# A change to a kernel

A Trainium2 kernel in raw Bass. Each change is traced through the code before it is run; then its result is given, and at the end why.

## The inputs

From the reference program:

~~~python
D_MODEL = 1024
BATCH = 1
SEQ = 512
DEPTH = 2
DEC_BATCH = 1
DEC_SEQ = 1024
PAST_LEN = 128
HEAD_DIM = 64
GRID_W = 64
Q_BLOCK = 128
ROT_DIM = HEAD_DIM // 4
ROPE_THETA = 500000.0
AXIAL_THETA = 10000.0
A_PATTERNS = ((128, 1), (512, 4), (2048, 16))
A_HEADS_PER_GROUP = 4
A_GROUPS = len(A_PATTERNS)
A_WIDTH = A_GROUPS * A_HEADS_PER_GROUP * HEAD_DIM
A_OUT = A_HEADS_PER_GROUP * HEAD_DIM
B_Q_HEADS = 12
B_KV_HEADS = 4
B_Q_WIDTH = B_Q_HEADS * HEAD_DIM
B_KV_WIDTH = B_KV_HEADS * HEAD_DIM
AB_IN = 3 * A_WIDTH + B_Q_WIDTH + 2 * B_KV_WIDTH
AB_OUT = A_OUT + B_Q_WIDTH
C_Q_HEADS = 16
C_KV_HEADS = 4
C_RADIUS = 128
C_Q_WIDTH = C_Q_HEADS * HEAD_DIM
C_KV_WIDTH = C_KV_HEADS * HEAD_DIM
C_IN = C_Q_WIDTH + 2 * C_KV_WIDTH
N_EXPERTS = 16
EXPERT_FF = 1024
CAPACITY_FACTOR = 2
N_EVEN = (DEPTH + 1) // 2
N_ODD = DEPTH // 2
NEG_INF = -1e30
EPS = 1e-6
kernel_name = "hybrid_dilated_axial_sink_ec_encoder"
_drawn_inputs = setup_inputs
def setup_inputs(seed: int = 0) -> dict:
    key = jax.random.key(seed)
    ks = jax.random.split(key, 20)
    f32 = jnp.float32
    def nrm(k, shape, scale):
        return jax.random.normal(k, shape, f32) * scale
    def gain(k, shape):
        return 1.0 + 0.05 * jax.random.normal(k, shape, f32)
    return {
        "x_prompt": nrm(ks[0], (BATCH, SEQ, D_MODEL), 1.0),
        "x_sample": nrm(ks[1], (DEC_BATCH, DEC_SEQ, D_MODEL), 1.0),
        "norm_mix": gain(ks[2], (DEPTH, D_MODEL)),
        "norm_ffn": gain(ks[3], (DEPTH, D_MODEL)),
        "w_in_ab": nrm(ks[4], (N_EVEN, D_MODEL, AB_IN), D_MODEL ** -0.5),
        "qn_a": gain(ks[5], (N_EVEN, A_GROUPS, HEAD_DIM)),
        "kn_a": gain(ks[6], (N_EVEN, A_GROUPS, HEAD_DIM)),
        "qn_b": gain(ks[7], (N_EVEN, HEAD_DIM)),
        "kn_b": gain(ks[8], (N_EVEN, HEAD_DIM)),
        "w_out_ab": nrm(ks[9], (N_EVEN, AB_OUT, D_MODEL), AB_OUT ** -0.5),
        "w_in_c": nrm(ks[10], (N_ODD, D_MODEL, C_IN), D_MODEL ** -0.5),
        "qn_c": gain(ks[11], (N_ODD, HEAD_DIM)),
        "kn_c": gain(ks[12], (N_ODD, HEAD_DIM)),
        "sink_c": nrm(ks[13], (N_ODD, C_Q_HEADS), 0.5),
        "w_out_c": nrm(ks[14], (N_ODD, C_Q_WIDTH, D_MODEL), C_Q_WIDTH ** -0.5),
        "w_router": nrm(ks[15], (DEPTH, D_MODEL, N_EXPERTS), D_MODEL ** -0.5),
        "w_gate": nrm(ks[16], (DEPTH, N_EXPERTS, D_MODEL, EXPERT_FF), D_MODEL ** -0.5),
        "w_up": nrm(ks[17], (DEPTH, N_EXPERTS, D_MODEL, EXPERT_FF), D_MODEL ** -0.5),
        "w_down": nrm(ks[18], (DEPTH, N_EXPERTS, EXPERT_FF, D_MODEL), EXPERT_FF ** -0.5),
    }
def setup_inputs(seed=0):
    import zlib
    import numpy as np
    out = dict(_drawn_inputs(seed))
    spreads = {}
    factors = {'norm_mix': 2.91,
     'qn_a': 5.127,
     'kn_a': 5.827,
     'qn_b': 5.88,
     'kn_b': 5.768,
     'qn_c': 5.93,
     'kn_c': 6.644,
     'sink_c': 8.0}
    for name, (base, spread) in spreads.items():
        noise = np.random.default_rng([zlib.crc32(name.encode()), seed]).standard_normal(out[name].shape)
        drawn = base * np.exp(spread * noise) if base else spread * noise
        out[name] = __import__('jax').numpy.asarray(drawn.astype(out[name].dtype))
    for name, factor in factors.items():
        out[name] = (out[name] * factor).astype(out[name].dtype)
    return out
~~~

## The kernel

This version passes the check below. Parts that the changes do not touch are left out, as marked.

~~~python
from contextlib import ExitStack
import numpy as np
import concourse.bass as bass
from concourse import mybir
F32 = mybir.dt.float32
F32R = mybir.dt.float32r
U32 = mybir.dt.uint32
ALU = mybir.AluOpType
ACT = mybir.ActivationFunctionType
AX = mybir.AxisListType
P = 128
SEQ, DEC_SEQ = 512, 1024
TOK = SEQ + DEC_SEQ
NT = TOK // P
PT = SEQ // P
D = 1024
KD = D // P
HD = 64
# ... lines 19 to 22 left out
CAP_P, CAP_S = 2 * SEQ // NE, 2 * DEC_SEQ // NE
CAP = CAP_P + CAP_S
EPS = 1e-6
SCALE = HD ** -0.5
REC = HD + 2
BLK = 4
# ... lines 29 to 31 left out
    tiles = []
# ... lines 33 to 40 left out
def rope_tables():
    part = []
    for kind in ("a1", "a4", "a16"):
        c, s = angles(positions(kind), HD // 4, 500000.0)
        part.append(np.stack([np.concatenate([c, c], -1), np.concatenate([-s, s], -1)], 2))
    part = np.stack(part).transpose(2, 0, 1, 3, 4)
    pos = positions("b")
    cr, sr = angles(pos // 64, HD // 2, 10000.0)
    cc, sc = angles(pos % 64, HD // 2, 10000.0)
    axial = np.stack([np.concatenate([cr, cr, cc, cc], -1), np.concatenate([-sr, sr, -sc, sc], -1)], 2)
    return np.ascontiguousarray(part), np.ascontiguousarray(axial.transpose(1, 0, 2, 3))
MASKS = {"c": (0, 384), "a": (384, 384), "mod4": (768, 128), "mod2": (896, 128)}
def mask_table():
    neg = np.float32(-1e30)
    q, k = np.arange(P)[:, None], np.arange(3 * P)[None] - P
    own = np.arange(P)[None]
# ... lines 57 to 59 left out
class Phase:
    def __init__(self, nc, state):
        self.nc, self.state = nc, state
        self.mem, self.sems, self.names = ExitStack(), ExitStack(), []
        state["n"] += 1
    def sb(self, name, shape, dt=F32):
        return self.mem.enter_context(self.nc.sbuf_tensor(f"{name}_{self.state['n']}", shape, dt))
    def psum(self, name, shape):
        return self.mem.enter_context(self.nc.psum_tensor(f"{name}_{self.state['n']}", shape, F32))
    def sem(self, name):
        s = self.sems.enter_context(self.nc.semaphore(f"{name}_{self.state['n']}"))
        self.names.append(s)
        return s
    def pool_dma_sem(self, name):
        return self.state["kept"].enter_context(self.nc.semaphore(f"{name}_{self.state['n']}"))
# ... lines 75 to 81 left out
        self.state["stack"], self.state["old"] = self.sems, self.names
class Chain:
    def __init__(self, eng, sem, base=0):
        self.eng, self.sem, self.base, self.n = eng, sem, base, 0
    def link(self, ins):
        ins.then_inc(self.sem, 1)
        self.n += 1
        self.eng.wait_ge(self.sem, self.base + self.n)
def wait_alone(eng, sem, value, tally):
    eng.wait_ge(sem, value)
    eng.sem_inc(tally, 1)
def spread(ap, axis, n):
    ap = ap.unsqueeze(axis)
    shape = list(ap.shape)
    shape[axis] = n
    return ap.broadcast_to(shape)
# ... lines 98 to 103 left out
    for _ in range(n):
        pe.matmul(bank, ident, ident, start=True, stop=True)
# ... lines 106 to 136 left out
def token_rows(rows, t, kind):
    g = t >= PT
# ... lines 139 to 145 stand in the diff
    def __init__(self, steps, turns, fresh, have, follows, split_out=()):
        self.have, self.follows, self.split_out = have, follows, split_out
        self.kinds = [st["kind"] for st in steps for _ in range(turns)]
        self.N, self.nq = len(self.kinds), steps[0]["nq"]
        self.total, self.dense = self.N * NT, self.kinds[0] == "b"
        self.units, self.groups = [], []
        for i, kind in enumerate(self.kinds):
# ... lines 153 to 164 left out
        self.norms = [(i, t) for i in range(self.N) if fresh[i] for t in range(NT)]
        self.norm_of = {(i, t): n for n, (i, t) in enumerate(self.norms)}
        self.events = self.dense_order() if self.dense else self.banded_order()
        self.count_batches()
    def unit(self, i, heads, new_group):
        segs = [(h, t) + keys(self.kinds[i], t) for h, t in heads]
# ... lines 171 to 191 left out
        pairs, events, started = self.nq // 2, [], bool(self.norm_of.get((0, 0)) == 0)
# ... lines 193 to 219 left out
    def dense_order(self):
# ... lines 221 to 225 left out
            tiles = [("P", i * NT + t) for t in range(PT + 2 if i == 0 else PT, NT)]
# ... lines 227 to 245 left out
        events = [("N", 0, 0), ("N", 0, 1), ("W", 0), ("W", 1), ("N", 1, 0), ("N", 1, 1), ("W", 2), ("W", 3)]
        turned, since = -1, {}
        def turn_up_to(n):
            nonlocal turned
            while turned < n:
# ... lines 251 to 262 stand in the diff
                if turned + 1 in since and since[turned + 1] >= 1:
# ... lines 264 to 277 stand in the diff
        for u, (_, _, batches, _) in enumerate(self.units):
            for k, blocks in enumerate(batches):
# ... lines 280 to 284 left out
                for s in spots:
                    last_in[s] = m
# ... lines 287 to 293 stand in the diff
                for k in range(len(self.units[e[1]][2])):
                    self.room["R", e[1], k] = len(self.rooms)
# ... lines 296 to 302 stand in the diff
    ph = Phase(nc, state)
    hTh, hTl = hT
    rt, em = roots[:, :, :, 0], roots[:, :, :, 1]
    squaring = name != "a"
    NS = len(steps)
    nq, nkv = steps[0]["nq"], steps[0]["nkv"]
    turns = steps[0]["w"].shape[0] - 1
    nh = nq + nkv
    NC = (nq + 2 * nkv) * HD
    dense, raw_out = name == "b", name == "a"
    KC = 512 if dense else 3 * P
    W = 64 if dense else 16
    S1, R1 = (2, 16) if dense else (1, 8)
    OC = REC if raw_out else HD
    N = turns * NS
    total = N * NT
    KW = KD // WQ
    pairs, single = nq // 2, nq % 2
# ... lines 321 to 327 stand in the diff
    fresh = [(order_of[i - 1] if i else None if name != "a" else 0) != order_of[i] for i in range(N)]
    have = WQ if loaded else 0
    skip = WQ if split else 0
    work = Work(steps, turns, fresh, skip, follow is not None, w_out["split"] if w_out else ())
    units, groups, events, batch0 = work.units, work.groups, work.events, work.batch0
    UT = len(units)
    wh, wl, raw, ident, ring0 = ring["high"], ring["low"], ring["raw"], ring["ident"], ring["first"]
    own = N * WQ
# ... lines 336 to 344 stand in the diff
    ss = ph.sb("ss", [P, 2, nh])
    ms = ph.sb("ms", [P, 2, nh])
# ... lines 347 to 359 stand in the diff
    rden = ph.sb("rden", [P, 4, SG])
    osb = ph.sb("osb", [P, OR, nq, OC])
    if masks is not None:
        MW = masks.shape[1]
        maskf = ph.sb("maskf", [P, MW])
# ... lines 365 to 370 left out
    psS = ph.psum("psS", [P, 2, 1024])
    psT = ph.psum("psT", [P, 2, 512])
    psP = ph.psum("psP", [P, 512])
    psO = ph.psum("psO", [P, 512])
    const_in, ident_in, gn_in = ph.sem("const_in"), ph.sem("ident_in"), ph.sem("gn_in")
    w_in = [ph.sem(f"w_in{x}") for x in range(RING)]
    x_in = [ph.sem(f"x_in{x}") for x in range(XH)]
    x_turned, x_high, x_low = ph.sem("x_turned"), ph.sem("x_high"), ph.sem("x_low")
    x_squared, rt_ready = ph.sem("x_squared"), ph.sem("rt_ready")
    w_high, w_split = ph.sem("w_high"), ph.sem("w_split")
    projected, evacuated, squared = ph.sem("projected"), ph.sem("evacuated"), ph.sem("squared")
    summed, gained, crossed = ph.sem("summed"), ph.sem("gained"), ph.sem("crossed")
    rstd_ready, normed, turned = ph.sem("rstd_ready"), ph.sem("normed"), ph.sem("turned")
    high_out, low_out = ph.sem("high_out"), ph.sem("low_out")
    scored, max_ready, exp_done = ph.sem("scored"), ph.sem("max_ready"), ph.sem("exp_done")
    p_turned, pT_dve, pT_act = ph.sem("p_turned"), ph.sem("pT_dve"), ph.sem("pT_act")
    pv_done, o_done, stored = ph.sem("pv_done"), ph.sem("o_done"), [ph.sem(f"stored{x}") for x in range(OR)]
# ... lines 388 to 395 stand in the diff
    def cols(q):
        return follow["cols"] if q >= own else NC
    def spot_of(q):
        return (ring0 + q) % RING
    def weights(q):
        if q >= own:
# ... lines 402 to 407 stand in the diff
        return slice(p % NT * P, (p % NT + 1) * P)
    def room_of(*key):
        return psT[:, work.room[key] % 2]
    def tile_done(g):
        i, segs = units[groups[g][-1]][0:2]
        return [i * NT + s[1] for s in segs if s[0] == nq - 1] if dense else [i * NT + segs[0][1]]
    with nc.Block() as block:
        @block.sync
        def _(sp):
            halves = 2 * len(work.norms)
            def load_x(x):
                if x >= halves:
                    return
                i, t = work.norms[x // 2]
# ... lines 422 to 428 stand in the diff
                if q >= RING:
                    i, quarter = divmod(q - RING, WQ)
                    sp.wait_ge(projected, 2 * (i * NT + NT - 1) + quarter // 2 + 1)
                sp.dma_start(raw_quarter(q), weights(q)).then_inc(w_in[(q - have) % RING], 16)
            def reorder_roots():
                sp.dma_start(roots_out.rearrange("(t p) x -> p t x", p=P), roots[:, 0]).then_inc(roots_stored, 16)
                sp.wait_ge(roots_stored, 16)
                for s, st in enumerate(steps[1:], 1):
                    for first, n in ((0, SEQ), (SEQ, DEC_SEQ)):
                        stride = STRIDES[st["kind"]][first > 0]
                        rows = roots_out[first:first + n].rearrange("(u p r) x -> p r u x", p=P, r=stride)
                        at = roots[:, s, first // P:(first + n) // P].rearrange("p (r u) x -> p r u x", r=stride)
                        sp.dma_start(at, rows).then_inc(roots_in, 16)
# ... lines 442 to 448 stand in the diff
                    sp.dma_start(sinks[:, :], sink).then_inc(mask_in, 16)
            if name == "b":
                sp.dma_start(ident, identity).then_inc(ident_in, 16)
# ... lines 452 to 475 left out
            for e in events:
                if e[0] == "N" and 2 * e[1] + e[2] >= early:
                    load_x(2 * e[1] + e[2] + XH)
# ... lines 479 to 485 stand in the diff
                        sp.dma_start(steps[s]["out"](turn, t), osb[:, p % OR].rearrange("p h c -> p (h c)"))\
                          .then_inc(stored[p % OR], 16)
# ... lines 488 to 500 left out
        def _(pool):
# ... lines 502 to 513 left out
            def head_roots(p):
                b = p % 2
                s, _, t = place(p)
                wait_alone(pool, evacuated, p + 1, tally)
                if p >= 2:
                    wait_alone(pool, normed, p - 1, tally)
# ... lines 520 to 531 stand in the diff
                                              ALU.mult, ALU.add))
                pool.tensor_tensor(rstd[:, b, :], ms[:, b, :], half[:, :], ALU.pow).then_inc(rstd_ready, 1)
            first = True
            for e in events:
                if squaring and e[0] == "N" and e[2] == 1:
                    token_root(e[1])
# ... lines 538 to 543 stand in the diff
        def _(act):
            def weight_high(q):
                if q < have:
                    act.wait_ge(loaded[q], 16)
                else:
                    act.wait_ge(w_in[(q - have) % RING], 16 * ((q - have) // RING) + 16)
                for k in range(KW):
                    ins = act.mul(wh[:, spot_of(q), k, 0:cols(q)], raw_quarter(q)[:, k], gn[:, q % WQ * KW + k:q % WQ * KW + k + 1])
                ins.then_inc(w_high, 1)
            def x_square(n, h):
# ... lines 554 to 560 stand in the diff
                         room_of("N", n, h).rearrange("p (k c) -> p k c", c=P)).then_inc(x_high, 1)
            def evacuate(p):
                b, (s, _, t) = p % 2, place(p)
                if p >= 2:
                    act.wait_ge(gained, p - 1)
                if squaring:
                    act.wait_ge(rt_ready, work.norm_of[0, t] + 1)
                elif p % (NT * turns) == 0 and s:
# ... lines 569 to 575 stand in the diff
                    act.wait_ge(turned, p - 1)
                act.activation(xn[:, p % 2, 0:nh * HD], xr[:, p % 2, :], ACT.Square).then_inc(squared, 1)
# ... lines 578 to 583 stand in the diff
                    act.copy(qT[0:HD, nq - 1, tile_cols(p)], ps[0:HD, pairs * P:pairs * P + P])
                act.copy(kT[:, :, 0, tile_cols(p)], ps[:, kblk:TC].rearrange("p (h c) -> p h c", c=P)).then_inc(high_out, 1)
            def exponentials(u):
                g = work.group_of[u]
                off = sum(len(units[x][1]) for x in groups[g] if x < u)
                segs = units[u][1]
                act.wait_ge(max_ready, u + 1)
# ... lines 591 to 601 stand in the diff
                ins.then_inc(exp_done, 1)
            def copy_turned(u, k):
                act.wait_ge(p_turned, batch0[u] + k + 1)
# ... lines 605 to 611 stand in the diff
                while given < n:
                    exponentials(given)
                    given += 1
            def squares():
                while to_square:
                    x_square(*to_square.pop(0))
            for e in events:
                if e[0] == "N":
# ... lines 620 to 622 left out
                    if e[1] == 0 and not dense:
                        squares()
# ... lines 625 to 639 stand in the diff
                    if e[2] == 1:
                        evacuate(e[1])
# ... lines 642 to 654 left out
        def _(dve):
# ... lines 656 to 664 left out
            def weight_low(q):
                dve.wait_ge(w_high, q - skip + 1)
                for k in range(KW):
                    ins = dve.scalar_tensor_tensor(wl[:, spot_of(q), k, 0:cols(q)], raw_quarter(q)[:, k],
# ... lines 669 to 674 left out
                dve.tensor_tensor(hTl[:, ks, tc], room_of("N", n, h).rearrange("p (k c) -> p k c", c=P),
                                  hTh[:, ks, tc].bitcast(F32), ALU.subtract).then_inc(x_low, 1)
# ... lines 677 to 683 left out
            def rotate(p):
# ... lines 685 to 694 stand in the diff
                if p >= 2:
# ... lines 696 to 704 left out
            def low(p):
# ... lines 706 to 711 left out
                dve.tensor_tensor(kT[:, :, 1, tc], ps[:, kblk:TC].rearrange("p (h c) -> p h c", c=P),
                                  kT[:, :, 0, tc].bitcast(F32), ALU.subtract).then_inc(low_out, 1)
            def maximum(u):
                g = work.group_of[u]
                i, segs = units[u][0:2]
                ns, w = len(segs), segs[0][3] * P
# ... lines 718 to 732 stand in the diff
                else:
                    h0 = i % turns * nq + segs[0][0]
                    chain.link(dve.scalar_tensor_tensor(nbias[:, r, hs], nmax[:, r, hs], -SCALE, nsink[:, h0:h0 + 2],
                                                        ALU.mult, ALU.min))
                    dve.tensor_tensor(sbias[:, r, hs], nbias[:, r, hs], sinks[:, h0:h0 + 2], ALU.add).then_inc(max_ready, 1)
            def output(g):
# ... lines 739 to 745 left out
                    dd = den2
# ... lines 747 to 756 stand in the diff
                    out = osb[:, p % OR]
                    dve.tensor_copy(out[:, :, 0:HD], o)
# ... lines 759 to 767 stand in the diff
                nonlocal stage
                while stage < x:
                    (total_of, rotate, scale)[stage](tile)
                    stage += 1
            def copies(u):
                for k in range(len(units[u][2])):
                    if not work.by_act(u, k):
                        dve.wait_ge(p_turned, batch0[u] + k + 1)
                        if work.before[u, k] >= 0:
                            dve.wait_ge(pv_done, work.before[u, k] + 1)
                        (slot, at), w = work.spot(u, k), len(units[u][2][k]) * P
                        dve.tensor_copy(pT[:, slot, at:at + w], room_of("R", u, k)[:, 0:w]).then_inc(pT_dve, 1)
# ... lines 780 to 795 stand in the diff
                    if not dense:
                        tile_up_to(3)
                if e[0] == "P" and e[2] == 1:
# ... lines 799 to 802 left out
                    if not dense:
# ... lines 804 to 813 stand in the diff
                    dve.tensor_tensor(ol[:, ks, :], ring["w_out"][:, e[1]], oh[:, ks, :].bitcast(F32), ALU.subtract)
        @block.tensor
        def _(pe):
# ... lines 817 to 822 stand in the diff
                if r >= 2:
                    kind, n, *k = work.rooms[r - 2]
                    if kind == "T":
# ... lines 826 to 831 stand in the diff
                x = 2 * n + h
# ... lines 833 to 839 stand in the diff
                if half == 0 and p:
                    pe.wait_ge(evacuated, p)
# ... lines 842 to 884 left out
            def weigh(g):
# ... lines 886 to 888 left out
                for u in groups[g]:
                    segs = units[u][1]
                    for k, blocks in enumerate(units[u][2]):
                        copied(u, k)
                        slot, at = work.spot(u, k)
                        for x, (c, j) in enumerate(blocks):
                            h, t, k0, nk, mask = segs[c]
                            kv = min(h, nkv - 1)
                            ins = pe.matmul(psO[:, (off + c) * HD:(off + c + 1) * HD],
                                            pT[:, slot, at + x * P:at + (x + 1) * P],
# ... lines 899 to 904 stand in the diff
            for e in events:
# ... lines 906 to 913 left out
                if e[0] == "S":
# ... lines 915 to 922 stand in the diff
AFF_ROWS = 112
# ... lines 924 to 931 left out
    ph = Phase(nc, state)
    aff, best, at = lists
    KW = KD // WQ
    ph.sb("room", [P, 3 * KD * D + 2 * D])
    wraw, ident, wh, wl, ob = ring["w_out"], ring["ident"], ring["out_high"], ring["out_low"], ring["out_rows"]
# ... lines 937 to 942 left out
    xb = ph.sb("xb", [P, 2, D])
# ... lines 944 to 964 left out
    const_in, w_split, high_w = ph.sem("const_in"), ph.sem("w_split"), ph.sem("high_w")
    o_in, x_in = [ph.sem("o_in0"), ph.sem("o_in1")], [ph.sem("x_in0"), ph.sem("x_in1")]
    merge_max, merge_exp, merged = ph.sem("merge_max"), ph.sem("merge_exp"), ph.sem("merged")
    turned, oh_out, ol_out = ph.sem("turned"), ph.sem("oh_out"), ph.sem("ol_out")
    multiplied, y_ready, squared = ph.sem("multiplied"), ph.sem("y_ready"), ph.sem("squared")
# ... lines 970 to 974 left out
    choice_order, tally, gained = ph.sem("choice_order"), ph.sem("tally"), ph.sem("gained")
# ... lines 976 to 983 left out
    tiles = lambda rows: rows.rearrange("(t p) d -> t p d", p=P)
# ... lines 985 to 1275 left out
        self.aff, self.best, self.at = lists
# ... lines 1277 to 1279 left out
        self.ps, self.ident, self.idx, self.gate = ps, ident, idx, gate
        self.order, self.found, self.turned = ph.sem("topk_order"), ph.sem("found"), ph.sem("topk_turned")
        self.chosen = ph.sem("chosen")
    def vector(self, dve):
        best, at, atf, aff = self.best, self.at, self.atf, self.aff
        back, backf, cols, late, n = self.back, self.backf, self.cols, self.late, AFF_ROWS
        first, second = slice(64, 64 + NE), slice(96, 96 + NE)
        chain = Chain(dve, self.order)
# ... lines 1288 to 1309 left out
        for k, rows in enumerate((self.best, self.atf, self.back, self.backf)):
# ... lines 1311 to 1316 left out
    ph = Phase(nc, state)
# ... lines 1318 to 1320 left out
    N = len(chunks)
# ... lines 1322 to 1333 left out
    cs, cp = ph.sb("cs", [P, D]), ph.sb("cp", [CAP_P, D])
# ... lines 1335 to 1350 left out
    pool_order, tally = ph.sem("pool_order"), ph.sem("tally")
# ... lines 1352 to 1620 left out
def encoder(nc, a, stop=99):
# ... lines 1622 to 1631 left out
    with ExitStack() as ctx:
        state = {"n": 0, "old": [], "stack": None, "kept": ctx}
# ... lines 1634 to 1637 left out
        ident = ctx.enter_context(nc.sbuf_tensor("ident", [P, P], F32))
# ... lines 1639 to 1658 left out
        def moe(layer, o_parts, rec, loaded, x_in, follow=()):
# ... lines 1660 to 1683 left out
        with high(1) as wh:
            with nc.sbuf_tensor("hTh1", [P, KD, TOK], F32R) as hTh, nc.sbuf_tensor("hTl1", [P, KD, TOK], F32R) as hTl:
# ... lines 1686 to 1691 left out
def lay_out(i):
# ... lines 1693 to 1706 left out
    def gains(q, k, nq, nkv=1):
        return rows(np.concatenate([q] * nq + [k] * nkv))
    part, axial = rope_tables()
    return {
# ... lines 1711 to 1715 left out
        "gain_ffn_col": np.stack([np.ascontiguousarray(x.reshape(KD, P).T) for x in i["norm_ffn"]]),
        "sink": rows(i["sink_c"][0]), "w_out_ab": i["w_out_ab"][0], "w_out_c": i["w_out_c"][0],
        "w_router": i["w_router"], "w_gate": i["w_gate"], "w_up": i["w_up"], "w_down": i["w_down"],
        "identity": np.eye(P, dtype=np.float32), "masks": mask_table(),
        "rope_a": part, "rope_c": np.ascontiguousarray(part[:, 0:1]), "rope_axial": np.ascontiguousarray(axial[:, None]),
    }
def kernel(**inputs):
    import concourse.bacc as _bacc
    from concourse.bass_utils import run_bass_kernel_spmd as _run
# ... lines 1725 to 1731 left out
~~~

## The check

Each version is built for the chip and then run in the instruction-level simulator with its race detector on. The run must end, and the outputs must be finite and agree with the reference within bounds. A version can fail by a data race, a semaphore race, a deadlock, NaN or inf, wrong values, a read of memory that it has not written, or a refusal by the build. The simulator fills memory that was never written with NaN and refuses most reads of bytes that still belong to an earlier tile.

## Change 1, to the kernel above

~~~diff
--- before.py
+++ after.py
@@ -139,7 +139,7 @@
     stride, first, n, u = STRIDES[kind][g], SEQ * g, (SEQ, DEC_SEQ)[g], t - PT * g
     r, part = divmod(u, n // stride // P)
     return rows[first:first + n].rearrange("(i r) c -> r i c", r=stride)[r, part * P:(part + 1) * P]
-RING, LAG, HELD = 6, 5, 4
+RING, LAG, HELD, SLOTS = 6, 5, 4, 3
 NC_MAX = 6 * HD
 LEAST = -3.0e38
 class Work:
@@ -251,12 +251,15 @@
                 turned += 1
                 events.append(("T", turned))
         for kind, n in plan:
+            if kind == "U" and n:
+                events += [("R", n), ("V", n - 1, 1)]
+            elif kind == "U":
+                events.append(("R", n))
             if kind == "P":
                 turn_up_to(n - 2)
                 events.extend(self.projection(n, self.norm_of.get((0, n + 2)) if n < NT else None))
                 since[n] = 0
             elif kind == "U":
-                events.append(("R", n))
                 if n + 2 < len(self.units):
                     turn_up_to(self.units[n + 2][3])
                     events.append(("S", n + 2))
@@ -264,14 +267,16 @@
                     turn_up_to(turned + 1)
                 for p in since:
                     since[p] += 1
-                events.append(("V", n))
+                if n:
+                    events.append(("O", n - 1))
+                events.append(("V", n, 0))
             else:
                 if kind == "S":
                     turn_up_to(self.units[n][3])
                 events.append((kind, n))
-        return events
+        return events + [("V", len(self.units) - 1, 1), ("O", len(self.units) - 1)]
     def by_act(self, u, k):
-        return k == 0 or (self.dense and u % 2 == 1)
+        return k == 0
     def count_batches(self):
         self.batch0, self.copies, n_act, n_dve = [0], [], 0, 0
         last_in, self.before = {}, {}
@@ -287,7 +292,7 @@
             self.batch0.append(self.batch0[-1] + len(batches))
         self.rooms, self.room = [], {}
         for e in self.events:
-            if e[0] in "TN":
+            if e[0] in "TNO":
                 self.room[e] = len(self.rooms)
                 self.rooms.append(e)
             if e[0] == "R":
@@ -296,7 +301,7 @@
                     self.rooms.append(("R", e[1], k))
     def spot(self, u, k):
         if self.dense:
-            return (self.batch0[u] + k) % 2, 0
+            return (self.batch0[u] + k) % SLOTS, 0
         return u % (self.nq // 2), self.units[u][2][k][0][0] * 3 * P
 def attention_phase(nc, state, name, steps, hT, roots, x_rows, norm_gain, identity, masks, mask0, table, roots_out, sink=None,
                     ring=None, loaded=None, split=False, follow=None, w_out=None):
@@ -321,7 +326,7 @@
     kblk = (pairs + single) * P
     TC = kblk + nkv * P
     OR = 4 if dense else 2
-    XH = {"b": 4, "a": 2, "c": 3}[name]
+    XH = {"b": 3, "a": 2, "c": 3}[name]
     HC = D // 2
     SG = 2 if dense else nq
     order_of = [st["order"] for st in steps for _ in range(turns)]
@@ -336,9 +341,10 @@
     oh, ol = ring["out_high"], ring["out_low"]
     gn = ph.sb("gn", [P, KD])
     gains = ph.sb("gains", [P, NS, nh * HD])
-    rope = ph.sb("rope", [P, NS, NT, 2, W])
+    rope = ph.sb("rope", [P, NT + 1, 3 * R1] if dense else [P, NS, NT, 2, W])
     half = ph.sb("half", [P, nh])
-    xb = ph.sb("xb", [P, XH, HC])
+    if not dense:
+        xb = ph.sb("xb", [P, XH, HC])
     ssx = ph.sb("ssx", [P, 2, 2])
     mx = ph.sb("mx", [P, 2])
     xr = ph.sb("xr", [P, 2, nh * HD])
@@ -347,13 +353,23 @@
     rstd = ph.sb("rstd", [P, 2, nh])
     xg = ph.sb("xg", [P, 2, nh * HD])
     qx = ph.sb("qx", [P, 2, nh, W])
-    qc = ph.sb("qc", [P, nh, W])
+    if not dense:
+        qc = ph.sb("qc", [P, nh, W])
     xn = ph.sb("xn", [P, 2, (nq + 2 * nkv) * HD])
+    qT_at = -(-nc.sbuf_base // 32) * 32
     qT = ph.sb("qT", [P, nq, TOK], F32R)
+    if dense:
+        x_places = [nc.alloc_sbuf_tensor_at(f"xb{x}_{state['n']}", [P, HC], F32, offset=qT_at + 4 * (x * TOK + TOK - HC))
+                    for x in range(XH)]
     kT = ph.sb("kT", [P, nkv, 2, TOK], F32R)
-    V = ph.sb("V", [P, NT, nkv * HD])
+    V = ph.sb("V", [P, NT, 2 * HD], F32R) if dense else ph.sb("V", [P, NT, nkv * HD])
     prob = ph.sb("prob", [P, 2, 2 * KC])
-    pT = ph.sb("pT", [P, 2, BLK * P]) if dense else ph.sb("pT", [P, nq // 2, 2 * KC])
+    if dense:
+        pT = ph.sb("pT", [P, SLOTS, BLK, 2, P], F32R)
+        v32 = ph.sb("v32", [P, 2, HD])
+        oT = ph.sb("oT", [P, 2, 2 * P])
+    else:
+        pT = ph.sb("pT", [P, nq // 2, 2 * KC])
     nmax = ph.sb("nmax", [P, 4, SG])
     nbias = ph.sb("nbias", [P, 4, SG])
     den = ph.sb("den", [P, 4, SG])
@@ -388,8 +404,10 @@
     dve_order, pool_order, sink_ready = ph.sem("dve_order"), ph.sem("pool_order"), ph.sem("sink_ready")
     half_ready, tally = ph.sem("half_ready"), ph.sem("tally")
     out_high = ph.sem("out_high")
+    v_split, o_summed, o_turned = ph.sem("v_split"), ph.sem("o_summed"), ph.sem("o_turned")
+    o_added, rden_ready = ph.sem("o_added"), ph.sem("rden_ready")
     mask_in, roots_stored, roots_in = ph.sem("mask_in"), ph.sem("roots_stored"), ph.sem("roots_in")
-    NCONST, NMASK = 1 + NS, (masks is not None) + (sink is not None)
+    NCONST, NMASK = (4 if dense else 1) + NS, (masks is not None) + (sink is not None)
     def place(p):
         i, t = divmod(p, NT)
         return i // turns, i % turns, t
@@ -402,6 +420,10 @@
             return follow["w"].rearrange("p (q k c) -> q p k c", q=WQ, c=cols(q))[q - own]
         i = q // WQ
         return steps[i // turns]["w"][i % turns].rearrange("p (q k c) -> q p k c", q=WQ, c=NC)[q % WQ]
+    def x_half(x):
+        return x_places[x % XH][:, :] if dense else xb[:, x % XH]
+    def o_half(u, c):
+        return psO[:, c * 2 * P:c * 2 * P + 2 * P] if len(units[u][1]) > 1 else psO[:, u % 2 * 2 * P:u % 2 * 2 * P + 2 * P]
     def raw_quarter(q):
         return raw[:, spot_of(q), :, 0:cols(q)]
     def tile_cols(p):
@@ -422,7 +444,7 @@
                 if x >= XH:
                     sp.wait_ge(x_squared if squaring else x_turned, x - XH + 1)
                 rows = token_rows(x_rows, t, work.kinds[i])
-                sp.dma_start(xb[:, x % XH], rows[:, x % 2 * HC:(x % 2 + 1) * HC]).then_inc(x_in[x % XH], 16)
+                sp.dma_start(x_half(x), rows[:, x % 2 * HC:(x % 2 + 1) * HC]).then_inc(x_in[x % XH], 16)
             def load_w(q):
                 if q >= own + WQ * (follow is not None):
                     return
@@ -442,7 +464,12 @@
             def load_constants():
                 for s, st in enumerate(steps):
                     sp.dma_start(gains[:, s, :], st["gain"]).then_inc(const_in, 16)
-                sp.dma_start(rope[:, :, :, :, :], table).then_inc(const_in, 16)
+                if dense:
+                    for tiles, at, c in ((slice(0, NT), slice(0, NT), 0), (slice(0, 1), slice(NT, NT + 1), 2 * R1)):
+                        sp.dma_start(rope[:, at, 0:R1], table[:, 0, tiles, 0, c:c + R1]).then_inc(const_in, 16)
+                        sp.dma_start(rope[:, at, R1:3 * R1], table[:, 0, tiles, 1, c:c + 2 * R1]).then_inc(const_in, 16)
+                else:
+                    sp.dma_start(rope[:, :, :, :, :], table).then_inc(const_in, 16)
                 if masks is not None:
                     sp.dma_start(maskf[:, :], masks).then_inc(mask_in, 16)
                 if sink is not None:
@@ -479,7 +506,7 @@
                 if e[0] == "P" and e[1] % NT == NT - 1:
                     for quarter in (0, 1):
                         load_w(e[1] // NT * WQ + RING + 2 * e[2] + quarter)
-                if e[0] == "V":
+                if e[0] == ("O" if dense else "V"):
                     for p in tile_done(e[1]):
                         s, turn, t = place(p)
                         sp.wait_ge(o_done, e[1] + 1)
@@ -520,12 +547,19 @@
                 pool.tensor_tensor(xg[:, b, :], xr[:, b, :], gains[:, s, :], ALU.mult).then_inc(gained, 1)
                 pool.wait_ge(gained, p + 1)
                 x = xg[:, b, :].rearrange("p (h c) -> p h c", c=HD)
-                sn = rope[:, s, t, 1, :]
+                if dense:
+                    pool.tensor_tensor(V[:, t, HD:], v32[:, b, :], V[:, t, 0:HD].bitcast(F32), ALU.subtract).then_inc(v_split, 1)
                 for a in range(S1):
                     for f in range(2):
                         c0, c1 = (2 * a + f) * R1, (2 * a + 1 - f) * R1
-                        ins = pool.tensor_tensor(qx[:, b, :, c0:c0 + R1], x[:, :, c1:c1 + R1],
-                                                 spread(sn[:, c0:c0 + R1], 1, nh), ALU.mult)
+                        sn = rope[:, NT if a else t, (1 + f) * R1:(2 + f) * R1] if dense else rope[:, s, t, 1, c0:c0 + R1]
+                        ins = pool.tensor_tensor(qx[:, b, :, c0:c0 + R1], x[:, :, c1:c1 + R1], spread(sn, 1, nh), ALU.mult)
+                if dense:
+                    wait_alone(pool, squared, p + 1, tally)
+                    turned_x = xr[:, b, :].rearrange("p (h c) -> p h c", c=HD)
+                    for c0 in range(0, HD, R1):
+                        cs = rope[:, NT if c0 >= 2 * R1 else t, 0:R1]
+                        ins = pool.tensor_tensor(turned_x[:, :, c0:c0 + R1], x[:, :, c0:c0 + R1], spread(cs, 1, nh), ALU.mult)
                 ins.then_inc(crossed, 1)
                 wait_alone(pool, summed, p + 1, tally)
                 chain.link(pool.tensor_scalar(ms[:, b, :], ss[:, b, :], 1.0 / HD, em[:, steps[s]["order"], t:t + 1],
@@ -538,6 +572,8 @@
                 if e[0] == "P" and e[2] == 1:
                     if first:
                         pool.wait_ge(const_in, 16 * NCONST)
+                        if dense:
+                            chain.link(pool.tensor_scalar(gains[:, 0, 0:nq * HD], gains[:, 0, 0:nq * HD], SCALE, None, ALU.mult))
                         first = False
                     head_roots(e[1])
         @block.scalar
@@ -554,7 +590,7 @@
                 x = 2 * n + h
                 if n >= 2:
                     act.wait_ge(rt_ready, n - 1)
-                act.activation(xb[:, x % XH], xb[:, x % XH], ACT.Square, accum_out=ssx[:, n % 2, h:h + 1]).then_inc(x_squared, 1)
+                act.activation(x_half(x), x_half(x), ACT.Square, accum_out=ssx[:, n % 2, h:h + 1]).then_inc(x_squared, 1)
             def x_high_part(n, h):
                 act.wait_ge(x_turned, 2 * n + h + 1)
                 act.copy(hTh[:, h * KD // 2:(h + 1) * KD // 2, tile_cols(work.norms[n][1])],
@@ -569,7 +605,11 @@
                     act.wait_ge(roots_in, 32 * s)
                 act.wait_ge(projected, 2 * p + 2)
                 act.copy(xr[:, b, :], psP[:, 0:nh * HD])
-                act.mul(V[:, t, :], psP[:, nh * HD:NC], rt[:, steps[s]["order"], t:t + 1]).then_inc(evacuated, 1)
+                if dense:
+                    if p >= 2:
+                        act.wait_ge(v_split, p - 1)
+                    act.mul(v32[:, b, :], psP[:, nh * HD:NC], rt[:, 0, t:t + 1])
+                act.mul(V[:, t, 0:nkv * HD], psP[:, nh * HD:NC], rt[:, steps[s]["order"], t:t + 1]).then_inc(evacuated, 1)
             def square(p):
                 act.wait_ge(evacuated, p + 1)
                 if p >= 2:
@@ -578,6 +618,8 @@
             def high(p):
                 ps = room_of("T", p)
                 act.wait_ge(turned, p + 1)
+                if dense and p == NT - HC // P:
+                    act.wait_ge(x_squared, 2 * len(work.norms))
                 act.copy(qT[:, 0:2 * pairs, tile_cols(p)].rearrange("p (a b) c -> p a b c", b=2),
                          spread(ps[:, 0:pairs * P].rearrange("p (a c) -> p a c", c=P), 2, 2))
                 if single:
@@ -591,11 +633,11 @@
                 if u >= 2:
                     act.wait_ge(p_turned, batch0[u - 1])
                 if g >= 4:
-                    act.wait_ge(o_done, g - 3)
+                    act.wait_ge(rden_ready if dense else o_done, g - 3)
                 for c, (h, t, k0, nk, mask) in enumerate(segs):
                     x = off + c
                     ins = act.activation(prob[:, u % 2, c * KC:c * KC + nk * P], psS[:, u % 2, c * 512:c * 512 + nk * P],
-                                         ACT.Exp, bias=nbias[:, g % 4, x:x + 1], scale=SCALE,
+                                         ACT.Exp, bias=nbias[:, g % 4, x:x + 1], scale=1.0 if dense else SCALE,
                                          accum_out=den[:, g % 4, x:x + 1])
                 if sink is not None and u == groups[g][-1]:
                     ins = act.activation(esink[:, g % 4, :], sbias[:, g % 4, :], ACT.Exp)
@@ -605,7 +647,18 @@
                 if work.before[u, k] >= 0:
                     act.wait_ge(pv_done, work.before[u, k] + 1)
                 (slot, at), w = work.spot(u, k), len(units[u][2][k]) * P
-                act.copy(pT[:, slot, at:at + w], room_of("R", u, k)[:, 0:w]).then_inc(pT_act, 1)
+                if dense:
+                    act.copy(pT[:, slot, :, 0, :], room_of("R", u, k).rearrange("p (x c) -> p x c", c=P)).then_inc(pT_act, 1)
+                else:
+                    act.copy(pT[:, slot, at:at + w], room_of("R", u, k)[:, 0:w]).then_inc(pT_act, 1)
+            def divide(u):
+                segs = units[u][1]
+                act.wait_ge(rden_ready, u + 1)
+                act.wait_ge(o_added, u + 1)
+                for c, (h, t, *_) in enumerate(segs):
+                    out = osb[:, (units[u][0] * NT + t) % OR, h]
+                    ins = act.mul(out, out, rden[:, u % 4, c:c + 1])
+                ins.then_inc(o_done, 1)
             scored_units, given, to_square = 0, 0, []
             def exponentials_up_to(n):
                 nonlocal given
@@ -625,15 +678,19 @@
                 if e[0] == "R":
                     exponentials_up_to(e[1] + 1)
                     for k in range(len(units[e[1]][2])):
-                        if work.by_act(e[1], k):
+                        if dense or work.by_act(e[1], k):
                             copy_turned(e[1], k)
                     exponentials_up_to(scored_units)
                 if e[0] == "S":
                     scored_units = e[1] + 1
                 if e[0] == "T":
+                    if dense:
+                        squares()
                     high(e[1])
                     if not dense:
                         exponentials_up_to(scored_units)
+                if e[0] == "O":
+                    divide(e[1])
                 if e[0] == "P":
                     exponentials_up_to(scored_units - dense)
                     squares()
@@ -685,10 +742,14 @@
                 b = p % 2
                 s, _, t = place(p)
                 x = xg[:, b, :].rearrange("p (h c) -> p h c", c=HD)
-                dve.wait_ge(gained, p + 1)
-                chain.link(dve.tensor_tensor(qc[:, :, :], x[:, :, 0:W], spread(rope[:, s, t, 0, :], 1, nh), ALU.mult))
+                if dense:
+                    part = xr[:, b, :].rearrange("p (h c) -> p h c", c=HD)
+                else:
+                    part = qc[:, :, :]
+                    dve.wait_ge(gained, p + 1)
+                    chain.link(dve.tensor_tensor(part, x[:, :, 0:W], spread(rope[:, s, t, 0, :], 1, nh), ALU.mult))
                 dve.wait_ge(crossed, p + 1)
-                chain.link(dve.tensor_tensor(x[:, :, 0:W], qc[:, :, :], qx[:, b, :, :], ALU.add))
+                chain.link(dve.tensor_tensor(x[:, :, 0:W], part, qx[:, b, :, :], ALU.add))
             def scale(p):
                 b = p % 2
                 dve.wait_ge(rstd_ready, p + 1)
@@ -718,15 +779,15 @@
                 off = sum(len(units[x][1]) for x in groups[g] if x < u)
                 r, hs = g % 4, slice(off, off + ns)
                 dve.wait_ge(scored, u + 1)
-                if masks is None:
-                    ins = dve.tensor_reduce(nmax[:, r, hs], psS[:, u % 2, :].rearrange("p (c k) -> p c k", c=ns)[:, :, 0:w],
-                                            AX.X, ALU.max)
-                else:
-                    at = segs[0][4] - mask0
-                    for c in range(ns):
-                        ps = psS[:, u % 2, c * 512:c * 512 + w]
-                        ins = dve.tensor_tensor_reduce(ps, ps, maskf[:, at:at + w], 1.0, LEAST, ALU.add, ALU.max,
-                                                       nmax[:, r, off + c:off + c + 1])
+                if dense:
+                    dve.tensor_reduce(nbias[:, r, hs], psS[:, u % 2, :].rearrange("p (c k) -> p c k", c=ns)[:, :, 0:w],
+                                      AX.X, ALU.max, negate=True).then_inc(max_ready, 1)
+                    return
+                at = segs[0][4] - mask0
+                for c in range(ns):
+                    ps = psS[:, u % 2, c * 512:c * 512 + w]
+                    ins = dve.tensor_tensor_reduce(ps, ps, maskf[:, at:at + w], 1.0, LEAST, ALU.add, ALU.max,
+                                                   nmax[:, r, off + c:off + c + 1])
                 chain.link(ins)
                 if sink is None:
                     dve.tensor_scalar(nbias[:, r, hs], nmax[:, r, hs], -SCALE, None, ALU.mult).then_inc(max_ready, 1)
@@ -747,10 +808,8 @@
                 if not raw_out:
                     chain.link(dve.reciprocal(rden[:, r, 0:ns], dd[:, r, 0:ns]))
                 p = i * NT + t
-                if h == 0:
-                    for x in range(p, p + (ns if dense else 1)):
-                        if x >= OR:
-                            dve.wait_ge(stored[x % OR], 16 * (x // OR))
+                if p >= OR:
+                    dve.wait_ge(stored[p % OR], 16 * (p // OR))
                 dve.wait_ge(pv_done, batch0[groups[g][-1] + 1])
                 o = psO[:, 0:ns * HD].rearrange("p (n c) -> p n c", c=HD)
                 if raw_out:
@@ -759,9 +818,43 @@
                     dve.tensor_copy(out[:, :, HD], nbias[:, r, :])
                     ins = dve.tensor_copy(out[:, :, HD + 1], den[:, r, :])
                 else:
-                    out = osb[:, p % OR:p % OR + ns, h] if dense else osb[:, p % OR]
+                    out = osb[:, p % OR]
                     ins = dve.tensor_tensor(out, o, spread(rden[:, r, 0:ns], 2, HD), ALU.mult)
                 ins.then_inc(o_done, 1)
+            def turned_low(u, k):
+                slot = work.spot(u, k)[0]
+                dve.wait_ge(pT_act, batch0[u] + k + 1)
+                dve.tensor_tensor(pT[:, slot, :, 1, :], room_of("R", u, k).rearrange("p (x c) -> p x c", c=P),
+                                  pT[:, slot, :, 0, :].bitcast(F32), ALU.subtract).then_inc(pT_dve, 1)
+            def join(u):
+                segs = units[u][1]
+                dve.wait_ge(pv_done, batch0[u] + 2)
+                if u >= 2:
+                    dve.wait_ge(o_turned, u - 1)
+                for c in range(len(segs)):
+                    ins = dve.tensor_reduce(oT[:, u % 2, c * P:(c + 1) * P], o_half(u, c).rearrange("p (f c) -> p c f", f=2),
+                                            AX.X, ALU.add)
+                ins.then_inc(o_summed, 1)
+            def add_halves(u):
+                i, segs = units[u][0:2]
+                ns, (h, t) = len(segs), segs[0][0:2]
+                if u >= 4:
+                    dve.wait_ge(o_done, u - 3)
+                dve.wait_ge(exp_done, u + 1)
+                dve.reciprocal(rden[:, u % 4, 0:ns], den[:, u % 4, 0:ns]).then_inc(rden_ready, 1)
+                p = i * NT + t
+                if h == 0:
+                    for x in range(p, p + ns):
+                        if x >= OR:
+                            dve.wait_ge(stored[x % OR], 16 * (x // OR))
+                dve.wait_ge(o_turned, u + 1)
+                dve.tensor_reduce(osb[:, p % OR:p % OR + ns, h],
+                                  room_of("O", u)[:, 0:ns * P].rearrange("p (n f c) -> p n c f", f=2, c=HD),
+                                  AX.X, ALU.add).then_inc(o_added, 1)
+            waiting = []
+            def maxima():
+                while waiting:
+                    maximum(waiting.pop(0))
             tile, stage = -1, 3
             split_high = [e[1] for e in events if e[0] == "OH"]
             def tile_up_to(x):
@@ -780,16 +873,25 @@
             for e in events:
                 if e[0] == "N":
                     x_low_part(e[1], e[2])
-                if e[0] == "R":
+                if e[0] == "R" and dense:
+                    turned_low(e[1], 0)
+                    if e[1]:
+                        join(e[1] - 1)
+                    turned_low(e[1], 1)
+                    tile_up_to(1)
+                elif e[0] == "R":
                     copies(e[1])
-                    if dense:
-                        tile_up_to(1)
-                if e[0] == "S":
+                if e[0] == "S" and dense and e[1] > 1:
+                    waiting.append(e[1])
+                elif e[0] == "S":
                     if e[1] == 0:
                         mask_constants()
                     maximum(e[1])
-                    if dense:
-                        tile_up_to(2)
+                if e[0] == "O":
+                    if e[1] == UT - 1:
+                        join(e[1])
+                    add_halves(e[1])
+                    tile_up_to(2)
                 if e[0] == "T":
                     tile_up_to(3 if tile == e[1] else 1)
                     low(e[1])
@@ -804,10 +906,11 @@
                         tile_up_to(1)
                 if e[0] == "W":
                     weight_low(e[1])
-                if e[0] == "V":
+                if e[0] == "V" and dense:
+                    maxima()
+                    tile_up_to(3)
+                elif e[0] == "V":
                     output(e[1])
-                    if dense:
-                        tile_up_to(3)
                 if e[0] == "OL":
                     dve.wait_ge(out_high, split_high.index(e[1]) + 1)
                     ks = slice(e[1] * KW, (e[1] + 1) * KW)
@@ -817,6 +920,9 @@
             if name == "b":
                 pe.wait_ge(ident_in, 16)
             def copied(u, k):
+                if dense:
+                    pe.wait_ge(pT_dve, batch0[u] + k + 1)
+                    return
                 pe.wait_ge(pT_act if work.by_act(u, k) else pT_dve, work.copies[batch0[u] + k])
             def room_free(key):
                 r = work.room[key]
@@ -826,6 +932,8 @@
                         pe.wait_ge(low_out, n + 1)
                     elif kind == "N":
                         pe.wait_ge(x_low, 2 * n + k[0] + 1)
+                    elif kind == "O":
+                        pe.wait_ge(o_added, n + 1)
                     else:
                         copied(n, k[0])
             def turn_x(n, h):
@@ -833,7 +941,7 @@
                 pe.wait_ge(x_in[x % XH], 16 * (x // XH) + 16)
                 room_free(("N", n, h))
                 for k in range(KD // 2):
-                    ins = pe.transpose(room_of("N", n, h)[:, k * P:(k + 1) * P], xb[:, x % XH, k * P:(k + 1) * P], ident)
+                    ins = pe.transpose(room_of("N", n, h)[:, k * P:(k + 1) * P], x_half(x)[:, k * P:(k + 1) * P], ident)
                 ins.then_inc(x_turned, 1)
             def project(p, half):
                 i, t = divmod(p, NT)
@@ -899,6 +1007,26 @@
                                             V[:, k0 + j, kv * HD:(kv + 1) * HD], start=(j == 0), stop=(j == nk - 1))
                         ins.then_inc(pv_done, 1)
                     off += len(segs)
+            def weigh_batch(u, k):
+                segs = units[u][1]
+                if k == 0:
+                    both = u > 0 and max(len(segs), len(units[u - 1][1])) > 1
+                    if u - 1 + both > 0:
+                        pe.wait_ge(o_summed, u - 1 + both)
+                    pe.wait_ge(v_split, units[u][3] + 1)
+                copied(u, k)
+                slot = work.spot(u, k)[0]
+                for x, (c, j) in enumerate(units[u][2][k]):
+                    k0, nk = segs[c][2:4]
+                    ins = pe.matmul(o_half(u, c), V[:, k0 + j, :], pT[:, slot, x, :, :].rearrange("p f c -> p (f c)"),
+                                    start=(j == 0), stop=(j == nk - 1))
+                ins.then_inc(pv_done, 1)
+            def turn_output(u):
+                pe.wait_ge(o_summed, u + 1)
+                room_free(("O", u))
+                for c in range(len(units[u][1])):
+                    ins = pe.transpose(room_of("O", u)[:, c * P:(c + 1) * P], oT[:, u % 2, c * P:(c + 1) * P], ident)
+                ins.then_inc(o_turned, 1)
             idle_bank = psS[:, 0, 0:P]
             if fresh[0]:
                 keep_busy(pe, idle_bank, ident, 3 if dense else 8)
@@ -915,8 +1043,12 @@
                     scores(e[1])
                 if e[0] == "R":
                     turn_probabilities(e[1])
-                if e[0] == "V":
+                if e[0] == "V" and dense:
+                    weigh_batch(e[1], e[2])
+                elif e[0] == "V":
                     weigh(e[1])
+                if e[0] == "O":
+                    turn_output(e[1])
             keep_busy(pe, idle_bank, ident, 9 if dense else 5)
     ph.close()
 ORDER = list(range(PT, NT)) + list(range(PT))
~~~

### Trace

1. The hunks, in order.
 - `SLOTS = 3`; `dense_order` splits V into `("V", n, 0/1)` and adds `("O", n)`; `by_act` becomes `k == 0`; O takes a `psT` room; `spot` uses `% SLOTS`.
 - `XH` for "b" goes from 4 to 3.
 - Dense `rope` shrinks, `xb` moves onto the tail of `qT`, `qc` goes, `V` gains a low half, `pT` holds high and low, and `v32` and `oT` are new.
 - New semaphores are `v_split`, `o_summed`, `o_turned`, `o_added`, `rden_ready`; `NCONST` becomes 4 + NS.
 - SP: `load_x` targets `x_half`, the rope loads in four DMAs, and stores follow O.
 - Pool: V low part, cosine product into `xr`, scaled gains.
 - ACT: `v32`, a wait in `high`, a new exponent scale, `divide`, and `squares()` at T.
 - DVE: `rotate`, `maximum`, `turned_low`, `join`, `add_halves`.
 - PE: `weigh_batch`, `turn_output`.

2. Order of a unit. A middle unit n emits R(n), V(n-1,1), possibly T, S(n+2), possibly T, O(n-1), V(n,0). The tail adds V(last,1), O(last). PV batches therefore complete in the order 2n, 2n+1, which matches `pv_done` counted against `batch0`. A unit has two batches: two segments of four blocks, or one of eight.

3. `pT` slots. Batch 2n reuses the slot of 2n-3 = (n-2,1), and 2n+1 reuses that of 2n-2 = (n-1,0). Both were weighed by PE before R(n), so `act.wait_ge(pv_done, work.before[u, k] + 1)` can be met. DVE follows by `pT_act`, and PE by `pT_dve`.

4. `psO` is 512 fp32, one bank. Could PE write one half while `join` reads the other? For a single-segment unit behind another single-segment unit `weigh_batch` waits only for `o_summed >= u-1`. The Trainium skill's PSUM page makes any overlap of two engines in one bank and quadrant an error, whichever columns they touch. PE's own stream has O(u-1) before V(u,0), and `turn_output(u-1)` waits `pe.wait_ge(o_summed, u)`. So `join(u-1)` ends before PE writes for u, and the suspicion closes. For a two-segment unit, c = 1 starts its group after c = 0 has ended, so the cleared bits do no harm.

5. Arithmetic. V is 128 wide (high, low) and the moving operand is 256 wide (high, low). `join` adds the two column halves, the transpose gives [q, 128], and `add_halves` adds the two 64s. Gains of q carry SCALE once, the norm uses the ungained `xr`, and `Exp` has scale 1.0 with `negate=True` for the bias. The values agree. Rope: row angles per tile, column angles from tile 0 in entry NT; a tile of 128 positions is two rows of 64, so column angles repeat. Five DMAs match `NCONST = 5`.

6. `xr` is now read by `rotate(p)` after Pool rewrites it. `evacuate(p+2)` waits `gained` before its copy. Does anything else order it? It also waits `projected >= 2(p+2)+2`; `turn_up_to(n - 2)` puts T(p) before P(p+2) on PE, and T takes the scaled tile that follows `rotate(p)`. The Trainium skill has matmuls start and complete in program order, so this ordering rests on T's unprinted wait for `normed`. Pool's rewrite follows `squared` and its own `gained` wait. No failure is shown here.

7. V of the next turn. A delayed V(n-1,1) could meet an evacuation of the same tile if a P stood between the last prompt unit and the next unit. The plan lines are left out, so no finding follows.

8. The small buffers. `rden` slot u%4: reciprocal(u) waits `o_done >= u-3`, covering `divide(u-4)`. `den`: `Exp(g)` waits `rden_ready >= g-3`, covering the reciprocal of g-4. `oT` waits `o_turned >= u-1`. `v32` waits `v_split >= p-1`. All hold.

9. The alias. `x_places[x]` covers columns 1024 to 1535 of `qT` head x, tiles 8 to 11, and three heads hold three slots. `high(8)` waits for all 24 squares. Two U events between P(8) and P(9) could bring T(8) ahead of N(11); the plan is left out. Growth is V 3072 + pT 8192 + v32 512 + oT 2048 - rope 3648 - xb 8192 - qc 1024 = 960 bytes; the total cannot be formed.

10. The first trips of the x ring, with `XH = 3`. Dense events begin N(0,0), N(0,1), W0, W1, N(1,0), N(1,1), W2, W3. Loads x = 0, 1, 2 need no wait. Load x = 3, for N(1,1), meets `sp.wait_ge(x_squared if squaring else x_turned, x - XH + 1)`, which is `x_squared >= 1`, since "b" has `squaring` true. Who gives that increment before N(1,1)? Only `x_square` on ACT increments `x_squared`.

11. ACT's program for those events. In the printed lines `squares()` runs at N only under `if e[1] == 0 and not dense`, which is false for "b". The others are at P and, newly, at T. Neither P nor T occurs among the eight opening events. W calls the weight split, and `weight_high` squares nothing.

12. ACT at N(1,1) reaches `act.wait_ge(x_turned, 2 * n + h + 1)`, that is `x_turned >= 4`. PE's fourth turn waits in `turn_x(1, 1)` for `pe.wait_ge(x_in[x % XH], 16 * (x // XH) + 16)` = `x_in[0] >= 32`. That is the load x = 3, held on SP for `x_squared >= 1`. The square of x = 0 sits in `to_square` behind ACT's own wait. The cycle is ACT, PE, SP, ACT. With four slots x = 3 needed no square, which is why the `not dense` exclusion was harmless before.

13. Could lines 620 to 622 break it? They are left out. They must hold the high part and the queueing that `squares()` empties, and "a" needs that queueing withheld. No printed line squares x = 0 earlier. `fresh[0]` is true for "b", so the norms do run.

14. Weighing. The `psO` halves, slot reuse and alias close or stay open on unprinted lines. The wait of steps 10 to 12 is met in the first two token tiles, on every schedule, by the printed lines. The forecast is that phase "b" stops there; the remaining doubt is the three unprinted ACT lines.

Verdict before the run: it deadlocks (chance of passing: 17 in 100).

### Result

The version passed the check. It also gave the right result on a Trainium2 chip.

## Why change 1 passed

A near version failed with a data race:

~~~text
RaceCondition: Single-core race (core 0)
WRITE(qT_1) without proper synchronization with prior op WRITE(xb2_1_56) which is Activation instruction #126, but this WRITE is only synchronized with Activation instructions through #123.
Prior Instruction I-1664 : ACT Activation wait:S[rt_ready_1]>=10 out=[dt.float32@xb2_1_56_set:[[512, 128], [1, 512]], dt.float32@ssx_1_set+3:[[4, 128], [1, 1]]] in=[dt.float32@xb2_1_56_set:[[512, 128], [1, 512]], 0, 1, 0] func=ActivationFunctionType.Square  update:S[x_squared_1]++1
Current Instruction I-1667 : ACT TensorCopy out=[dt.float32r@qT_1_set+4096:[[4608, 64], [1, 128]]] in=[dt.float32@psT_1_set+128:[[1024, 64], [1, 128]]] 
~~~

From that version to this one (the hunks that bear on the fault; 4 others are left out):

~~~diff
--- before.py
+++ after.py
@@ -615,4 +619,6 @@
                 ps = room_of("T", p)
                 act.wait_ge(turned, p + 1)
+                if dense and p == NT - HC // P:
+                    act.wait_ge(x_squared, 2 * len(work.norms))
                 act.copy(qT[:, 0:2 * pairs, tile_cols(p)].rearrange("p (a b) c -> p a b c", b=2),
                          spread(ps[:, 0:pairs * P].rearrange("p (a c) -> p a c", c=P), 2, 2))
~~~

The riskiest place is the new alias. `x_places` puts the three input slots on columns 1024 to 1535 of the three `qT` heads, so ACT's squares and `high` now write the same bytes under two names.

The near version's message shows this. `ssx_1_set+3` is n odd, h = 1, and `rt_ready_1` >= 10 is n - 1, so n = 11 and x = 23. Slot 23 % 3 = 2 is `xb2`. The later write, at `qT_1_set+4096`, is 2 × 1536 + 1024: head 2, tile 8, on 64 partitions. That is the `single` copy in `high(8)`. Both run on ACT, the square earlier, but the copy was ordered only through instruction #123 and the square is #126.

The rule, which the message shows for ACT: issue order on that engine does not order two overlapping writes; the later needs a wait that covers the earlier's completion, or an explicit drain.

This version adds, under `if dense and p == NT - HC // P`, `act.wait_ge(x_squared, 2 * len(work.norms))`. The condition holds at p = 8 alone, and the value waited for is 24, all the squares. It stands before the `qT` copies, so it covers all three slots; tiles 9 to 11 follow on ACT. `squares()` before `high` at each T issues queued squares ahead of ACT's wait. The near version's effect on a chip: not run.

The trace in hindsight. Steps 11, 12 and 14 went wrong. They took step 13's "No printed line squares x = 0 earlier" as proof of a cycle "on every schedule", although step 13 granted that lines of ACT's N branch are left out. A certain deadlock cannot rest on that; the printed lines alone leave the cycle undecided. The near version's message also refutes it: it names `xb2_1_56` holding x = 23 with three slots, so x = 3 had been loaded.

ACT's W branch is not printed either: it can only be among lines 642 to 654. So step 11's account of W was unsupported, and step 14 was wrong to leave only "the three unprinted ACT lines" in doubt.

Step 9 named the saving wait but asked only whether T(8) could come before N(11). It did not ask whether a square already issued on ACT has completed when `high(8)` writes, which is what the wait settles. The printed `x_places` offset and the `p == NT - HC // P` line show it. For the usual order, `self.norm_of.get((0, n + 2))` puts N(11) with P(9), and `turn_up_to(n - 2)` asks for T(8) only at P(10).

To carry over. When a change lays one buffer over part of another, find the first write under the name used later and check for a completion wait covering the last access under the name used earlier, even on the same engine. Do not call a deadlock certain when the waiting engine's own branch is partly left out.
